# A change to a kernel

A Trainium2 kernel in raw Bass. Each change is traced through the code before it is run; then its result is given, and at the end why.

## The inputs

From the reference program:

~~~python
D_MODEL = 1024
BATCH = 1
SEQ = 512
DEPTH = 2
CHUNK = 64
LN_EPS = 1e-5
GMLP_HEADS = 4
GMLP_WIDTH = D_MODEL
GMLP_HEAD_DIM = GMLP_WIDTH // GMLP_HEADS
GMLP_BLOCK = 128
POOL_WINDOWS = (2, 4, 8, 16)
POOL_GROUPS = len(POOL_WINDOWS)
POOL_WIDTH = D_MODEL
POOL_GROUP_DIM = POOL_WIDTH // POOL_GROUPS
EVEN_IN = 3 * GMLP_WIDTH + 2 * POOL_WIDTH
EVEN_MIX = GMLP_WIDTH + POOL_WIDTH
MLA_HEADS = 16
MLA_NOPE = 128
MLA_ROPE = 64
MLA_V = 128
MLA_Q_RANK = 256
MLA_KV_RANK = 128
MLA_WIDTH = MLA_HEADS * MLA_V
ODD_IN = MLA_Q_RANK + MLA_KV_RANK + MLA_ROPE + MLA_WIDTH
ROPE_THETA = 10000.0
Q_BLOCK = 128
ATTN_SCALE = (MLA_NOPE + MLA_ROPE) ** -0.5
DEEPNORM_ALPHA = (2.0 * DEPTH) ** 0.25
DEEPNORM_BETA = (8.0 * DEPTH) ** -0.25
N_EVEN = (DEPTH + 1) // 2
N_ODD = DEPTH // 2
D_MIX = D_MODEL
D_RET = D_MIX // 2
D_SB = D_MIX - D_RET
RET_HEADS = 4
RET_HEAD_DIM = D_RET // RET_HEADS
SB_HEADS = 8
SB_HEAD_DIM = D_SB // SB_HEADS
ROPE_BASE = 10000.0
EPS = 1e-6
ADA_SCALE = 0.2
def setup_inputs(seed=0):
    out = dict(first_inputs(seed))
    for name, value in second_inputs(seed + 1).items():
        if name != "x":
            out[name + "_2"] = value
    return out
def setup_inputs(seed=0):
    import zlib
    import numpy as np
    out = dict(_drawn_inputs(seed))
    spreads = {}
    factors = {'ada_b': 8.0,
     'gmlp_norm_g': 8.0,
     'gmlp_norm_b': 8.0,
     'gmlp_bs': 8.0,
     'pool_b': 8.0,
     'pool_scale': 4.383,
     'mla_q_norm_g': 8.0,
     'mla_kv_norm_g': 8.0,
     'norm_g_2': 8.0,
     'b_ada_2': 3.576,
     'final_g_2': 2.809}
    for name, (base, spread) in spreads.items():
        noise = np.random.default_rng([zlib.crc32(name.encode()), seed]).standard_normal(out[name].shape)
        drawn = base * np.exp(spread * noise) if base else spread * noise
        out[name] = __import__('jax').numpy.asarray(drawn.astype(out[name].dtype))
    for name, factor in factors.items():
        out[name] = (out[name] * factor).astype(out[name].dtype)
    return out
~~~

## The kernel

This version passes the check below. Parts that the changes do not touch are left out, as marked.

~~~python
import itertools
from contextlib import ExitStack
import numpy as np
import concourse.bass as bass
from concourse import mybir
F32 = mybir.dt.float32
F32R = mybir.dt.float32r
I32 = mybir.dt.int32
ALU = mybir.AluOpType
ACT = mybir.ActivationFunctionType
AX = mybir.AxisListType
P = 128
D = 1024
S = 512
# ... lines 15 to 33 left out
HALF_BLOCKS = 4
ITEMS = 2 * HALF_BLOCKS + DC - HALF_BLOCKS
# ... lines 36 to 65 left out
def plan_steps():
# ... lines 67 to 112 left out
    def border(l, last):
        ln, both = l < 3, l == 2
# ... lines 115 to 122 left out
        def blocks(part):
            steps.append(dict(op="blocks" if l < 4 else "final", l=l, part=part))
# ... lines 125 to 127 left out
        s, rho = column_sums(0)
# ... lines 129 to 131 left out
        if both:
            steps.append(dict(op="stat_bcast", **rho))
            out_half(1, at[2], at[3])
        left = dict(s=s["stat"], rho=both and rho["stat"])
# ... lines 136 to 138 left out
        blocks(0)
        steps[-1].update(left)
        steps.append(dict(op="out_add", l=l - 1, last=last[-1:], half=1))
        blocks(1)
# ... lines 143 to 145 left out
        s, rho = column_sums(1)
        right = dict(s=s["stat"], rho=both and rho["stat"])
# ... lines 148 to 150 left out
        if both:
            steps.append(dict(op="fours", l=l, items=range(3, 4)))
            steps.append(dict(op="stat_bcast", **rho))
        if l < 4:
            steps.append(dict(op="fours", l=l, items=range({1: 3, 2: 4, 3: 2}[l], ITEMS)))
        blocks(2)
        steps[-1].update(right, left_rho=left["rho"])
# ... lines 158 to 190 left out
    steps.append(dict(op="mixb_split", part=range(6)))
    steps.append(dict(op="out_early"))
    pool_mm(3)
    steps.append(dict(op="mixb_split", part=(6, 7), T=T))
# ... lines 195 to 243 left out
    for l in (2, 3):
        base = 8 * (l - 2)
        norm = None
        for u in range(8):
# ... lines 248 to 280 left out
            if u == 7:
                steps.append(dict(op="mix_split", l=l, high=range(2), low=range(4)))
            chunk("VT", None, l=l, u=u, g=base + u, tmp=u >= SP_PAIRS, cast=u >= SP_PAIRS)
            after_tile(T)
            if u == 7:
                steps.append(dict(op="mix_split", l=l, high=range(2, 6), low=range(4, 6)))
# ... lines 287 to 289 left out
        def out_part(*part):
            steps.append(dict(op="out_part", l=l, T=T, C=C, part=part))
# ... lines 292 to 297 left out
        steps.append(dict(op="mix_split", l=l, high=(6,), low=(6,)))
# ... lines 299 to 305 left out
        steps.append(dict(op="mix_split", l=l, high=(7,), low=(7,)))
# ... lines 307 to 316 left out
def build(nc, wt, adat, colst, matst, rmatst, xt, pos, wst, bst, poolt, decayt, rot, out):
# ... lines 318 to 327 left out
    with ExitStack() as ctx:
        def sem(name):
            return ctx.enter_context(nc.semaphore(name))
# ... lines 331 to 390 left out
        sum1 = place("sum1", [P, S], F32)
# ... lines 392 to 476 left out
        bank = ctx.enter_context(nc.psum_tensor("bank", [P, 8, S], F32))
# ... lines 478 to 506 left out
        lower_done = sem("lower_done")
        seen_done = sem("seen_done")
        chunk_full = sem("chunk_full")
        chunk_taken = sem("chunk_taken")
        post_done = sem("post_done")
        val_done = sem("val_done")
        cast_done = sem("cast_done")
        cols_done = sem("cols_done")
        first_full = sem("first_full")
        first_cols = sem("first_cols")
        ada_half = sem("ada_half")
        h_t = sem("h_t")
        h_hi_done = sem("h_hi_done")
        h_v_done = sem("h_v_done")
        h_lo_done = sem("h_lo_done")
        left_full = sem("left_full")
        left_done = sem("left_done")
        x_new = sem("x_new")
        sums_done = sem("sums_done")
        last_sq = sem("last_sq")
        sq_part_done = sem("sq_part_done")
        gains_done = sem("gains_done")
        gain_part_done = sem("gain_part_done")
# ... lines 530 to 535 stand in the diff
        str_done = sem("str_done")
        stb_done = sem("stb_done")
        stb_scale = sem("stb_scale")
        v_var_done = sem("v_var_done")
        v_sd_done = sem("v_sd_done")
        rows_full = sem("rows_full")
        rb_done = sem("rb_done")
        ws_done = sem("ws_done")
        sv_full = sem("sv_full")
        sv_taken = sem("sv_taken")
        pad_done = sem("pad_done")
        mixb_hi_done = sem("mixb_hi_done")
        mixb_lo_done = sem("mixb_lo_done")
        ang_done = sem("ang_done")
        trig_done = sem("trig_done")
        sq_done = sem("sq_done")
        qk_val = sem("qk_val")
        qk_hi = sem("qk_hi")
        qk_lo = sem("qk_lo")
        fin_done = sem("fin_done")
        out_done = sem("out_done")
        sc_full = sem("sc_full")
        max_done = sem("max_done")
# ... lines 559 to 666 left out
        def cols_full(si):
            return sum(d["lhs"] != "derived" for d in stats[:si + 1])
        def split_with(T):
            if T in spare_tiles:
                return []
            if T + 1 in spare_tiles:
                return [T + 2]
            tiles = [T + 1] if T + 1 < NT else []
            return tiles + [T + 2] if T + 2 in spare_tiles else tiles
        LEFT, RIGHT, ALL = slice(0, S // 2), slice(S // 2, S), slice(0, S)
        HALVES = (LEFT, RIGHT)
        def columns(d):
            return slice(0, NB) if d["half"] is None else slice(2 * d["half"], 2 * d["half"] + 2)
        BLOCK = [(k, tok) for tok in HALVES for k in range(HALF_BLOCKS)] + [(k, ALL) for k in range(HALF_BLOCKS, DC)]
        MIX_ORDER = [4, 5, 6, 7, 0, 1, 2, 3]
        av_parts = av_both[:].rearrange("p b e (x r) -> p b (e x) r", r=64)
        av_high, av_low = av_parts[:, :, 0:4:3, :], av_parts[:, :, 1:3, :]
        H_T_BASE = {1: 0, 2: ITEMS, 3: 2 * ITEMS}
        RET_UNIT = [8 * (r // RH) + SP_PAIRS + r % RH for r in range(2 * RH)]
        HEAD_CHUNK = tile_done[head_tile - 1][1]
        stats = [d for d in steps if d["op"] == "stat_cols"]
        RET_INDEX = {d["stat"]: i for i, d in enumerate(d for d in stats if d["lhs"] == "ret2")}
# ... lines 689 to 694 stand in the diff
        kinds = [d for d in steps if d["op"] == "chunk"]
        Y_CHUNK = {d["g"]: d["C"] for d in kinds if d["kind"] == "Y" and d["e"] == 1}
        AG_CHUNK = {d["g"]: d["C"] for d in kinds if d["kind"] == "AG"}
        PAIRED = {d["C"] for d in kinds if (d["kind"], d.get("h"), d.get("c")) == ("V", 0, 0)}
        FOURS = {d["C"]: kinds[i:i + 4] for i, d in enumerate(kinds) if (d["kind"], d.get("n", d.get("u"))) in
                 (("QC", 0), ("AQ", 0))}
        IN_FOURS = {C + i for C in FOURS for i in range(4)}
        BORDER_FOUR = dict(zip((1, 2, 3), FOURS.values()))
        OUT0_FIRST = next(d for d in kinds if d["kind"] == "OUT0")
        OUT1_FIRST = next(d for d in kinds if d["kind"] == "OUT1")
        OUT1_EARLY = 6
        FIRST_TURN = {d["l"]: d for d in kinds if d["kind"] == "VT" and d["u"] == 0}
        OUT3_SECOND = next(d for d in kinds if d["kind"] == "OUT3" and d["n"] == 2)
        OUT3_EARLY = 4
        ENTRY_REDUX = next(d["C"] for d in kinds if d["kind"] == "redux" and d["units"] == GROUPS[3])
        QC_CHUNK = min(d["C"] for d in kinds if d["kind"] == "QC")
        XB_LAST = max(d["C"] for d in kinds if d["kind"] == "XB")
        SPLIT_POST = {d["C"]: d["post"] for d in kinds if d["kind"] in ("AQ", "AK", "VT") and d["u"] < SP_PAIRS}
        LAST_IN_HALVES = [d for d in kinds if d.get("halves")]
        HALF_COUNT = {d["C"]: i + 1 for i, d in enumerate(LAST_IN_HALVES)}
        CHUNK_BANK, RIGHT_BANK, BEFORE_IN_BANK, last_in = {}, {}, {}, {}
        for d in kinds:
# ... lines 717 to 745 left out
        before = None
# ... lines 747 to 756 left out
        def _(sp):
# ... lines 758 to 813 left out
            for half, tok in enumerate(HALVES):
                for n in range(DC):
                    sp.wait_ge(fin_done, DC * half + n + 1)
                    sp.dma_start(out[:, n, tok], outf[:, n, tok]).then_inc(out_done, 16)
            sp.wait_ge(out_done, 32 * DC)
        @block.tensor
        def _(pe):
# ... lines 821 to 848 left out
            def fours(l, items):
# ... lines 850 to 856 left out
                def product(d, k, tok, start, stop):
                    T, a = d["T"], k * HD + d["sub"] * P
                    return mm3(bank[:, CHUNK_BANK[d["C"]], tok], w_hi[wb[T]][:, a:a + P], w_lo[wb[T]][:, a:a + P],
                               h_hi[:, k, tok], h_lo[:, k, tok], start, stop)
                rounds = [j for j in items if BLOCK[j][0] < FOUR_ROUNDS]
                for j in rounds:
                    k, tok = BLOCK[j]
                    pe.wait_ge(h_lo_done, H_BASE[l] + j + 1)
                    for d in order:
# ... lines 866 to 872 left out
                        product(d, k, tok, j == 0, False)
                if ITEMS - 1 in items:
                    for d in four:
                        for k in range(FOUR_ROUNDS, DC):
                            pe.wait_ge(h_lo_done, H_BASE[l] + ITEMS - DC + k + 1)
# ... lines 878 to 880 left out
            def out_half(d):
                tok = HALVES[d["half"]]
                for c, k in d["pairs"]:
# ... lines 884 to 896 left out
                    dst = bank[:, (RIGHT_BANK if d["half"] else CHUNK_BANK)[C], tok]
                    ins = mm3(dst, w_hi[wb[T]][:, a:a + P], w_lo[wb[T]][:, a:a + P], rh[:, f_in, tok],
                              rl[:, f_in, tok], first, final)
# ... lines 900 to 908 left out
            def last_sums(l, half):
                blocks = (2 * half, 2 * half + 1)
# ... lines 911 to 917 left out
                for i, part in enumerate((sum2, sum1)):
                    for b in blocks:
                        pe.matmul(bank[:, 7, NB * i + b:NB * i + b + 1], part[:, b * P:(b + 1) * P], ones[:, 0:1],
# ... lines 921 to 927 left out
                for b in blocks:
# ... lines 929 to 931 left out
                for b in blocks:
# ... lines 933 to 954 left out
            def out_part(d):
                T, C = d["T"], d["C"]
                for i in d["part"]:
# ... lines 958 to 1166 left out
            for d in steps:
# ... lines 1168 to 1200 left out
                elif op == "out_part":
                    if d["l"] == 3 and d["part"] == (DC - 1,):
# ... lines 1203 to 1205 left out
                elif op == "stat_cols":
                    lhs, si = d["lhs"], d["stat"]
                    column = ones[:, 0:1]
                    blocks = [slice(b * P, (b + 1) * P) for b in range(NB)]
# ... lines 1210 to 1213 left out
                    elif lhs == "squares":
# ... lines 1215 to 1217 left out
                        for b in (2 * d["half"], 2 * d["half"] + 1):
                            pe.matmul(bank[:, 7, b:b + 1], sum2[:, blocks[b]], column, start=b == 0, stop=False,
                                      skip_group_check=True)
                        pe.wait_ge(last_sq, squares_counted(d["border"] - 1, d["half"]) - 1)
                        for b in (2 * d["half"], 2 * d["half"] + 1):
                            pe.matmul(bank[:, 7, b:b + 1], sum1[:, blocks[b]], column, start=False, stop=False,
                                      skip_group_check=True)
                        pe.wait_ge(last_sq, squares_counted(d["border"] - 1, d["half"]))
                        for b in (2 * d["half"], 2 * d["half"] + 1):
                            ins = pe.matmul(bank[:, 7, b:b + 1], sqr[:, blocks[b]], column, start=False, stop=True,
                                            skip_group_check=True)
                    else:
                        if lhs in ("q2", "kv2"):
                            pe.wait_ge(sq_done, 1 if lhs == "q2" else 2)
                        else:
                            r = RET_INDEX[si]
# ... lines 1234 to 1237 left out
                        for b in range(NB):
                            ins = pe.matmul(bank[:, 7, b:b + 1], src[:, blocks[b]], column, start=True, stop=True)
                    ins.then_inc(stc_done, 1)
                elif op == "stat_bcast":
                    pe.wait_ge(str_done, d["stat"] + 1)
                    columns = range(NB) if d["half"] is None else (2 * d["half"], 2 * d["half"] + 1)
                    if d["half"] == 1:
                        if d["border"] == 4:
                            pe.wait_ge(fin_done, DC)
                        elif d["border"] == 2 and d["lhs"] == "sums":
                            pe.wait_ge(ln_t, HALF_BLOCKS)
# ... lines 1249 to 1256 left out
                    ins.then_inc(stb_done, 1)
# ... lines 1258 to 1353 left out
        def _(act):
            link = chain(act, "act")
            def split_tile(T):
                n = early_columns(T)
                act.wait_ge(w_landed[wb[T]], landed[T])
                j = T - head_tile
                if 2 <= j < MH // 2:
                    act.wait_ge(ql_full, 2 * (j - 1))
                elif j == MH // 2:
                    act.wait_ge(v_full, 2 * (j - 1))
                else:
                    wait_tile_done(act, before_in[T])
                act.activation(w_hi[wb[T]][:, 0:n], w_raw[wb[T]][:, 0:n], ACT.Copy).then_inc(w_hi_done, 1)
            def split_late(T, c):
                act.wait_ge(v_full, 2 * (T - head_tile - 1))
                act.activation(w_hi[wb[T]][:, c], w_raw[wb[T]][:, c], ACT.Copy).then_inc(uv_hi_done, 1)
            def high(l, j):
                k, tok = BLOCK[j]
                t = x[:, k, tok] if l == 1 else tmp[:, j % 2, tok]
                act.wait_ge(h_t, H_T_BASE[l] + j + 1)
                act.activation(h_hi[:, k, tok], t, ACT.Identity, scale=h_scale[:, l, k:k + 1],
                               bias=h_shift[:, l, k:k + 1]).then_inc(h_hi_done, 1)
            def stream(k):
                j = k + HALF_BLOCKS
                act.wait_ge(h_v_done, H_BASE[1] + j + 1)
                act.wait_ge(h_hi_done, H_BASE[1] + j + 1)
                act.activation(x[:, k, :], x[:, k, :], ACT.Identity, scale=col("ln_g", k),
# ... lines 1381 to 1387 stand in the diff
                if part == 0:
                    act.wait_ge(cols_done, l)
                if l == 2:
                    if part == 0:
                        affine(0)
                        affine(1)
                        high(2, 0)
                        affine(2)
                    elif part == 1:
                        high(2, 1)
                        affine(3)
                        high(2, 2)
# ... lines 1400 to 1406 stand in the diff
                    return
                for j in (range(0, 3), range(3, HALF_BLOCKS), range(HALF_BLOCKS, ITEMS))[part]:
                    high(l, j)
                    if l == 1 and j >= 2 * HALF_BLOCKS:
                        k = 2 * (j - 2 * HALF_BLOCKS)
                        stream(k)
                        stream(k + 1)
            def split_heads(d):
                kind, src = d["kind"], bank[:, CHUNK_BANK[d["C"]], :]
                if kind == "VT":
                    wait_unit_out(act, d["g"] - 1)
                    ins = act.activation(av_high, src.rearrange("p (b e r) -> p b e r", b=NB, e=2), ACT.Copy)
                else:
                    wait_unit_scores(act, d["g"] - 1)
                    for e in range(2):
                        own, other = slice(64 * e, 64 * e + 64), slice(64 - 64 * e, P - 64 * e)
                        if kind == "AK":
                            ins = act.activation(k_both[own, e, :], src[own, :], ACT.Copy)
                        else:
                            act.activation(q_dup[own, e, :], src[own, :], ACT.Copy, scale=0.125)
                            ins = act.activation(q_dup[other, e, :], src[own, :], ACT.Copy, scale=0.125)
                ins.then_inc(chunk_taken, 1)
            def chunk(d):
# ... lines 1430 to 1447 left out
                func, scale, bias = ACT.Copy, 1.0, 0.0
# ... lines 1449 to 1484 left out
            act.activation(rmats[:, 0:3, :].rearrange("p a b -> p (a b)"), rmats_raw[:, 0:3 * P],
                           ACT.Copy).then_inc(masks_done, 1)
            v_count = 0
            for d in steps:
# ... lines 1489 to 1497 left out
                        act.activation(v_sd[:], v_mv[:, :, 1], ACT.Sqrt, bias=col("eps", 0)).then_inc(v_sd_done, 1)
                elif op == "stat_cols":
                    c = columns(d)
                    act.wait_ge(stv_done, d["stat"] + 1)
                    act.activation(st_sd[:, c], st_var[:, c], ACT.Sqrt,
                                   bias=eps_ln[:] if d["mean"] else eps_rho[:] if d["lhs"] == "derived" else
                                   col("eps", d["eps"])).then_inc(sts_done, 1)
                elif op == "h" and d["l"] == 0:
                    for k in range(DC):
                        act.wait_ge(first_cols, k // 4 + 1)
                        act.wait_ge(x_landed[k // 2], 16)
                        act.activation(h_hi[:, k, :], x[:, k, :], ACT.Identity, scale=h_scale[:, 0, k:k + 1],
                                       bias=h_shift[:, 0, k:k + 1]).then_inc(h_hi_done, 1)
                elif op == "out_add":
                    l, half = d["l"], d["half"]
                    tok = HALVES[half]
                    act.wait_ge(sums_done, l + 1)
                    for c in d["last"]:
                        if half == 0:
                            act.wait_ge(left_done, HALF_COUNT[c["C"]])
                        else:
                            act.wait_ge(post_done, c["post"])
                        dst = sqr if c["n"] == DC - 1 else sum1
                        act.activation(dst[:, tok], x[:, c["n"], tok], ACT.Square).then_inc(last_sq, 1)
                elif op == "blocks":
                    blocks(d["l"], d["part"])
                elif op == "mixb_split" and "T" in d:
                    for n in d["part"]:
                        act.wait_ge(post_done, post_of["Y", 0, n, 0])
                        act.activation(mixb_hi[:, n, :], park[:, n, :], ACT.Copy).then_inc(mixb_hi_done, 1)
                elif op == "trig":
                    act.wait_ge(ang_done, 1)
                    act.activation(sin1[:], ang[:, 1, :], ACT.Sin, scale=col("inv", 1)).then_inc(trig_done, 1)
                    act.wait_ge(ang_done, 2)
                    act.activation(cos1[:], ang[:, 2, :], ACT.Sin).then_inc(trig_done, 1)
                elif op == "head_entry":
                    act.wait_ge(qr_full, 1)
                    act.activation(qr_f[:], bank[:, 5, :], ACT.Copy).then_inc(qr_taken, 1)
                    act.wait_ge(qn_full, 1)
                    act.activation(qn_hi[:], bank[:, 7, :], ACT.Copy).then_inc(qn_hi_done, 1)
                    act.wait_ge(qr_val, 1)
                    for e in range(2):
                        r = slice(64 * e, 64 * e + 64)
                        act.activation(q_rot[0][e][r, :], rope_y[r, :], ACT.Copy).then_inc(qr_hi_done, 1)
                    act.wait_ge(ql_full, 1)
                    act.activation(ql_hi[:], bank[:, 7, :], ACT.Copy).then_inc(ql_hi_done, 1)
                    split_tile(splits_in(-1))
                elif op == "head":
                    t = d["h"]
                    here, ahead, before = 0 <= t < MH, t + 1 < MH, 0 <= t - 1 < MH
                    def exp(i):
# ... lines 1549 to 1557 left out
                    def copy_turned(i):
# ... lines 1559 to 1563 left out
                        act.activation(pT[:, 0:i + 1, i * P:(i + 1) * P],
                                       bank[:, bk, c0:c0 + (i + 1) * P].rearrange("p (a b) -> p a b", b=P),
                                       ACT.Copy).then_inc(t_taken, 1)
                    def copy_values(half):
# ... lines 1568 to 1571 left out
                        act.activation(v_tok[half][:].rearrange("p b d -> p (b d)"), bank[:, 5, :],
                                       ACT.Copy).then_inc(v_taken, 1)
                    def high_query():
                        act.wait_ge(qn_full, t + 2)
                        act.wait_ge(ql_full, t + 1)
                        act.activation(qn_hi[:], bank[:, 7, :], ACT.Copy).then_inc(qn_hi_done, 1)
                    T = splits_in(t)
                    def cast_rope(j):
# ... lines 1580 to 1582 left out
                        for e in range(2):
                            r = slice(64 * e, 64 * e + 64)
                            act.activation(q_rot[j % 2][e][r, :], rope_y[r, :], ACT.Copy).then_inc(qr_hi_done, 1)
# ... lines 1586 to 1597 left out
                    if rope_pair_at(t) is not None:
# ... lines 1599 to 1601 left out
                        act.activation(qr_f[:], bank[:, 5, :], ACT.Copy).then_inc(qr_taken, 1)
# ... lines 1603 to 1614 left out
                    if ahead and here:
                        act.wait_ge(ql_full, t + 2)
                        act.wait_ge(sc_full, NB * (t + 1))
                        act.activation(ql_hi[:], bank[:, 7, :], ACT.Copy).then_inc(ql_hi_done, 1)
# ... lines 1619 to 1630 left out
                elif op == "att_scores":
                    r = RH * (d["l"] - 2) + d["u"] - SP_PAIRS
                    for i in range(3):
                        n = (S, S, 2 * P)[i]
                        act.wait_ge(rs_val, 3 * r + i + 1)
                        act.activation(sp_hi[:, i, 0:n], sp_f[:, i, 0:n], ACT.Copy).then_inc(rs_hi_done, 1)
                elif op == "mix_split":
                    l = d["l"]
                    act.wait_ge(chunk_full, AG_CHUNK[8 * (l - 2) + 7] + 1)
                    for i in d["high"]:
                        k = MIX_ORDER[i]
                        act.wait_ge(mixf_done, 8 * (l - 2) + i + 1)
                        act.activation(h_hi[:, k, :], mixf[:, k, :], ACT.Copy).then_inc(m_hi_done, 1)
                elif op == "att_out" and d["u"] < SP_PAIRS:
                    act.wait_ge(ao_full, SP_PAIRS * (d["l"] - 2) + d["u"] + 1)
                    act.activation(o_other[0:64, :], bank[64:P, 2, :], ACT.Copy).then_inc(ao_other, 1)
                    act.activation(o_other[64:P, :], bank[0:64, 3, :], ACT.Copy).then_inc(ao_other, 1)
                elif op == "att_mid":
                    u, l = d["u"], d["l"]
                    if u < SP_PAIRS:
                        s = SP_PAIRS * (l - 2) + u
                        for i in range(5):
                            act.wait_ge(turned_full, 5 * s + i + 1)
                            act.activation(sp_hi[:, i, :], bank[:, 2 + i, :], ACT.Copy).then_inc(a_hi_done, 1)
# ... lines 1655 to 1661 left out
        def _(dve):
            link = chain(dve, "dve")
            def split_tile(T):
                n = early_columns(T)
                dve.wait_ge(w_hi_done, T + 1)
                dve.tensor_tensor(w_lo[wb[T]][:, 0:n], w_raw[wb[T]][:, 0:n], f(w_hi[wb[T]][:, 0:n]),
                                  ALU.subtract).then_inc(w_lo_done, 1)
            def split_late(T, c):
                dve.wait_ge(uv_hi_done, T - head_tile - 1)
                dve.tensor_tensor(w_lo[wb[T]][:, c], w_raw[wb[T]][:, c], f(w_hi[wb[T]][:, c]),
                                  ALU.subtract).then_inc(uv_lo_done, 1)
# ... lines 1673 to 1729 left out
            def chunk(d):
# ... lines 1731 to 1750 left out
                elif kind == "V":
# ... lines 1752 to 1763 left out
                    for i in range(2):
                        ins = dve.tensor_scalar(vn[:, h % 2, 2 * c + i, :], t[:, i * HD:(i + 1) * HD],
                                                v_mv[:, i, 0:1], v_rs[:, i:i + 1], ALU.subtract, ALU.mult)
# ... lines 1767 to 1769 left out
                elif kind == "Z":
# ... lines 1771 to 1773 left out
                    ins = dve.tensor_tensor(mixa_lo[:, n, :], park[:, n, :], f(mixa_hi[:, n, :]), ALU.subtract)
                elif kind == "XB":
# ... lines 1776 to 1790 left out
                    ins = dve.scalar_tensor_tensor(pooled[:, g % 2, n % 2, :], cur[:, PAD:], 1.0 / win,
                                                   src[:, PAD:], ALU.mult, ALU.subtract)
# ... lines 1793 to 1804 left out
                elif kind in ("OUT2", "OUT3"):
                    if n == 0:
                        dve.wait_ge(x_new, DC + ITEMS)
# ... lines 1808 to 1810 left out
                elif kind == "VT" and d["u"] < SP_PAIRS:
                    ins = dve.tensor_tensor(av_low, bank[:, CHUNK_BANK[C], :].rearrange("p (b e r) -> p b e r", b=NB, e=2),
                                            f(av_high), ALU.subtract)
                elif kind in ("AQ", "AK") and d["u"] < SP_PAIRS:
                    for e in range(2):
                        own, other = slice(64 * e, 64 * e + 64), slice(64 - 64 * e, P - 64 * e)
                        if kind == "AK":
                            ins = dve.tensor_tensor(k_both[other, e, :], bank[own, CHUNK_BANK[C], :], f(k_both[own, e, :]),
                                                    ALU.subtract)
                        else:
                            ins = dve.scalar_tensor_tensor(q_low[own, e, :], bank[own, CHUNK_BANK[C], :], 0.125,
                                                           f(q_dup[own, e, :]), ALU.mult, ALU.subtract)
                elif kind in ("AQ", "AK"):
# ... lines 1824 to 1828 left out
                    ins = dve.tensor_tensor(lo, rot_y[:], f(hi), ALU.subtract)
                elif kind == "VT":
                    dve.wait_ge(cast_done, d["cast"] + 1)
                    ins = dve.tensor_tensor(av_lo[:].rearrange("p b r -> p (b r)"), t,
                                            f(av_hi[:].rearrange("p b r -> p (b r)")), ALU.subtract)
                ins.then_inc(post_done, 1)
            def out_add(d):
                l, half = d["l"], d["half"]
                tok = HALVES[half]
                for c in d["last"]:
                    C, n = c["C"], c["n"]
                    if half == 0:
                        dve.wait_ge(left_full, HALF_COUNT[C])
                    else:
                        dve.wait_ge(chunk_full, C + 1)
                    dve.wait_ge(post_done, (c if half else d["last"][0])["post"] - 1)
                    g = 8 * (3 * l + 2) + n
                    weight = gate[:, l, n:n + 1] if l < 2 else mod[:, g:g + 1]
                    dst = (RIGHT_BANK if half else CHUNK_BANK)[C]
                    dve.scalar_tensor_tensor(x[:, n, tok], bank[:, dst, tok], weight, x[:, n, tok], ALU.mult,
                                             ALU.add).then_inc(post_done if half else left_done, 1)
            def low(l, j):
                k, tok = BLOCK[j]
                dve.wait_ge(h_hi_done, H_BASE[l] + j + 1)
                dve.wait_ge(h_v_done, H_BASE[l] + j + 1)
                dve.tensor_tensor(h_lo[:, k, tok], tmp[:, 2 + j % 2, tok], f(h_hi[:, k, tok]),
                                  ALU.subtract).then_inc(h_lo_done, 1)
            def plain(l, j, si):
                k, tok = BLOCK[j]
                if j in (0, HALF_BLOCKS):
                    dve.wait_ge(stb_scale, 2 * l - 1 + (j > 0))
                link(dve.tensor_tensor(x[:, k, tok], x[:, k, tok], bank[:, 6, tok], ALU.mult))
                if j in (0, HALF_BLOCKS):
# ... lines 1862 to 1867 stand in the diff
                    dve.wait_ge(stb_done, si + 1)
                if l == 2:
                    dve.wait_ge(x_new, DC + j + 1)
                dve.tensor_tensor(tmp[:, j % 2, tok], x[:, k, tok], bank[:, 4 if l == 2 else 6, tok],
                                  ALU.mult).then_inc(h_t, 1)
            def blocks(d):
                l, part, si, rho = d["l"], d["part"], d["s"], d["rho"]
                if l == 2 and part == 0:
                    plain(2, 0, si)
                    derived_root(rho)
                    plain(2, 1, si)
                    scaled(2, 0, rho)
                    plain(2, 2, si)
                    low(2, 0)
                elif l == 2 and part == 1:
                    scaled(2, 1, rho)
                    plain(2, 3, si)
                    low(2, 1)
                    scaled(2, 2, rho)
                elif l == 2:
                    low(2, 2)
                    scaled(2, 3, d["left_rho"])
# ... lines 1890 to 1900 stand in the diff
                    dve.memset(f(q_low[64:P, 0, :]), 0.0)
                    dve.memset(f(q_low[0:64, 1, :]), 0.0)
                else:
                    turn = plain if l == 1 else scaled
                    if part == 0:
                        turn(l, 0, si)
                        turn(l, 1, si)
                        low(l, 0)
                        turn(l, 2, si)
                    elif part == 1:
                        low(l, 1)
                        turn(l, 3, si)
                        low(l, 2)
                    else:
                        low(l, 3)
                        turn(l, 4, si)
                        for j in range(5, ITEMS):
                            turn(l, j, si)
                            low(l, j - 1)
                        low(l, ITEMS - 1)
            def final(d):
                half = d["part"] // 2
                tok = HALVES[half]
                dve.wait_ge(stb_done, d["s"] + 1)
                for n in (range(5), range(5, DC), range(DC))[d["part"]]:
                    dve.scalar_tensor_tensor(outf[:, n, tok], x[:, n, tok], col("final_g", n), bank[:, 6, tok],
                                             ALU.mult, ALU.mult).then_inc(fin_done, 1)
            def h_low(k):
                dve.wait_ge(h_hi_done, k + 1)
                dve.wait_ge(h_v_done, k + 1)
                dve.tensor_tensor(h_lo[:, k, :], tmp[:, 2 + k % 2, :], f(h_hi[:, k, :]),
                                  ALU.subtract).then_inc(h_lo_done, 1)
# ... lines 1933 to 1951 left out
            def statistics(d):
                si, w, c = d["stat"], 1.0 / d["width"], columns(d)
                def held(i):
                    return bank[:, 7, NB * i + c.start:NB * i + c.stop]
                dve.wait_ge(stc_done, cols_full(si))
# ... lines 1957 to 1964 left out
                if d["mean"]:
# ... lines 1966 to 1968 left out
                    dve.tensor_tensor(var, var, sq, ALU.subtract).then_inc(stv_done, 1)
                    if d["border"] == 2:
                        dve.scalar_tensor_tensor(p, mean, gain_sum[:, 1:2], held(3), ALU.mult, ALU.add)
                        link(dve.scalar_tensor_tensor(u, mean, gain_sum[:, 0:1], held(2), ALU.mult, ALU.subtract))
# ... lines 1973 to 1976 left out
                dve.wait_ge(sts_done, si + 1)
# ... lines 1978 to 1982 left out
            def derived_root(si):
                c = columns(stats[si])
                dve.wait_ge(sts_done, si + 1)
                dve.reciprocal(st_rho[:, c], st_sd[:, c]).then_inc(str_done, 1)
            def angles():
# ... lines 1988 to 1992 left out
                for dst, turn, more in ((a1, 0.0, 0.0), (a2, 0.25, HALF_PI)):
                    link(dve.tensor_scalar(rope_t[:], a0, INV_2PI, turn, ALU.mult, ALU.add))
                    link(dve.tensor_scalar(rope_t[:], rope_t[:], ROUND, None, ALU.add))
                    link(dve.tensor_scalar(rope_t[:], rope_t[:], ROUND, None, ALU.subtract))
# ... lines 1997 to 2015 left out
            def rope_low(j, e):
# ... lines 2017 to 2019 left out
                dve.tensor_tensor(rot[other, :], rope_y[r, :], f(rot[r, :]), ALU.subtract).then_inc(qr_lo_done, 1)
            def head(t):
# ... lines 2022 to 2024 left out
                def low_query():
                    dve.wait_ge(qn_hi_done, t + 2)
                    dve.tensor_tensor(qn_lo[:], bank[:, 7, :], f(qn_hi[:]), ALU.subtract).then_inc(qn_lo_done, 1)
# ... lines 2028 to 2051 left out
                if ahead and here:
                    dve.wait_ge(ql_hi_done, t + 2)
                    dve.tensor_tensor(ql_lo[:], bank[:, 7, :], f(ql_hi[:]), ALU.subtract).then_inc(ql_lo_done, 1)
# ... lines 2055 to 2081 left out
            for d in steps:
# ... lines 2083 to 2119 left out
                elif op == "mixb_split":
                    for n in d["part"]:
                        dve.wait_ge(mixb_hi_done, n + 1)
                        dve.tensor_tensor(mixb_lo[:, n, :], park[:, n, :], f(mixb_hi[:, n, :]),
                                          ALU.subtract).then_inc(mixb_lo_done, 1)
# ... lines 2125 to 2139 left out
                elif op == "blocks":
                    blocks(d)
# ... lines 2142 to 2170 left out
                elif op == "q_norm":
                    dve.wait_ge(stb_done, d["s"] + 1)
# ... lines 2173 to 2175 left out
                    for c in range(2):
                        dve.wait_ge(qk_hi, c + 1)
                        dve.tensor_tensor(qc_lo[:, c, :], qkv[:, c, :], f(qc_hi[:, c, :]),
                                          ALU.subtract).then_inc(qk_lo, 1)
                elif op == "kv_norm":
                    dve.wait_ge(stb_done, d["s"] + 1)
# ... lines 2182 to 2185 left out
                    dve.tensor_tensor(kv_lo[:], kv_f[:], f(kv_hi[:]), ALU.subtract).then_inc(qk_lo, 1)
                elif op == "k_rope":
                    rope(qkv[:, 3, :], cos1[:], sin1[:], rope_t[:], rope_y[:], 32, qk_val)
                    dve.wait_ge(qk_hi, 4)
                    dve.tensor_tensor(kr_lo[:], rope_y[:], f(kr_hi[:]), ALU.subtract).then_inc(qk_lo, 1)
                elif op == "head_entry":
# ... lines 2192 to 2194 left out
                    dve.tensor_tensor(qn_lo[:], bank[:, 7, :], f(qn_hi[:]), ALU.subtract).then_inc(qn_lo_done, 1)
# ... lines 2196 to 2198 left out
                    dve.tensor_tensor(ql_lo[:], bank[:, 7, :], f(ql_hi[:]), ALU.subtract).then_inc(ql_lo_done, 1)
# ... lines 2200 to 2228 left out
                elif op == "att_scores":
# ... lines 2230 to 2241 left out
                    for i in range(3):
                        n = (S, S, 2 * P)[i]
                        dve.wait_ge(rs_hi_done, 3 * r + i + 1)
                        dve.tensor_tensor(sp_lo[:, i, 0:n], sp_f[:, i, 0:n], f(sp_hi[:, i, 0:n]),
                                          ALU.subtract).then_inc(rs_lo_done, 1)
                elif op == "att_mid" and d["u"] < SP_PAIRS:
                    s = SP_PAIRS * (d["l"] - 2) + d["u"]
                    dve.wait_ge(turned_full, 5 * (s + 1))
                    for i in range(5):
                        dve.wait_ge(a_hi_done, 5 * s + i + 1)
                        dve.tensor_tensor(sp_lo[:, i, :], bank[:, 2 + i, :], f(sp_hi[:, i, :]),
                                          ALU.subtract).then_inc(a_lo_done, 1)
# ... lines 2254 to 2263 left out
                elif op == "ret_norm":
                    k = d["u"] - SP_PAIRS
                    g = 8 * (d["l"] - 2) + d["u"]
                    dve.wait_ge(stb_done, d["s"] + 1)
# ... lines 2268 to 2271 left out
                elif op == "mix_split":
                    l = d["l"]
                    for i in d["low"]:
                        k = MIX_ORDER[i]
                        dve.wait_ge(m_hi_done, DC * (l - 2) + i + 1)
                        dve.tensor_tensor(h_lo[:, k, :], mixf[:, k, :], f(h_hi[:, k, :]),
                                          ALU.subtract).then_inc(m_lo_done, 1)
                elif op == "late_low":
                    for t in split_with(d["T"]):
                        split_tile(t)
                    if d["ada"]:
                        ada_pieces(d["T"])
                elif op == "final":
                    final(d)
        @block.gpsimd
        def _(pool):
            link = chain(pool, "pool")
            def cast(dst, src):
                return pool.tensor_scalar(dst, src, 1.0, None, ALU.mult)
            def sums(n, mean):
                if mean:
                    if n == 0:
                        link(pool.tensor_scalar(sum1[:], x[:, 0, :], 1.0, None, ALU.mult))
                    else:
                        link(pool.tensor_tensor(sum1[:], sum1[:], x[:, n, :], ALU.add))
                if n == 0:
                    link(pool.tensor_tensor(sum2[:], x[:, 0, :], x[:, 0, :], ALU.mult))
                else:
                    link(pool.tensor_tensor(sqr[:], x[:, n, :], x[:, n, :], ALU.mult))
                    ins = pool.tensor_tensor(sum2[:], sum2[:], sqr[:], ALU.add)
                    if n == (DC - 2 if mean else DC - 3):
# ... lines 2303 to 2308 stand in the diff
            pool.tensor_scalar(strict, f(upper), -1.0, 1.0, ALU.mult, ALU.add).then_inc(lower_done, 1)
            for d in steps:
                op = d["op"]
                if op in ("att_scores", "att_scores2") and d["u"] < SP_PAIRS:
                    s = SP_PAIRS * (d["l"] - 2) + d["u"]
                    if s == 0 and op == "att_scores":
                        pool.wait_ge(lower_done, 1)
                    for t in range(3) if op == "att_scores" else range(3, 5):
                        at = sorted(c0 // P + i for _, i, c0 in Z_TILES[t])
                        blocks = beta[:, t, :].rearrange("p (b r) -> p b r", r=P)
                        blocks = blocks[:, at[0]:at[-1] + 1:max(at[-1] - at[0], 1), :]
                        pool.wait_ge(keep_done, 5 * s + t + 1)
                        pool.tensor_tensor(blocks, blocks, strict.unsqueeze(1).broadcast_to([P, len(at), P]),
                                           ALU.mult).then_inc(seen_done, 1)
                if op == "chunk":
                    kind, C, l = d["kind"], d["C"], d.get("l", 0)
                    if "cast" in d and d.get("u", SP_PAIRS) >= SP_PAIRS:
                        if "val" in d:
                            pool.wait_ge(val_done, d["val"] + 1)
                        else:
                            pool.wait_ge(chunk_taken, taken(C + 1))
                        t = tmp[:, d["m"] % 4, :]
                        if kind == "Z":
# ... lines 2332 to 2339 left out
                    if kind[:3] == "OUT" and not d.get("halves"):
                        pool.wait_ge(post_done, d["post"])
                        sums(d["n"], l < 2)
                elif op == "att_out" and d["u"] < SP_PAIRS:
                    pool.wait_ge(ao_sum, 2 * (SP_PAIRS * (d["l"] - 2) + d["u"] + 1))
                    pool.wait_ge(chunk_taken, taken(AG_CHUNK[d["g"]] + 1))
                    pool.tensor_tensor(mixf[:, RH + d["u"], :], o_sum[:], ag[:, d["g"] % 2, :],
                                       ALU.mult).then_inc(mixf_done, 1)
                elif op == "mixb_split":
                    pool.wait_ge(chunk_full, XB_LAST + 1)
                    for n in () if "T" in d else d["part"]:
                        pool.wait_ge(post_done, post_of["Y", 0, n, 0])
                        cast(mixb_hi[:, n, :], park[:, n, :]).then_inc(mixb_hi_done, 1)
                elif op == "h" and d["l"] == 0:
                    for k in range(DC):
                        pool.wait_ge(first_cols, k // 4 + 1)
                        pool.wait_ge(x_landed[k // 2], 16)
                        if k >= 2:
                            pool.wait_ge(h_lo_done, k - 1)
                        pool.tensor_scalar(tmp[:, 2 + k % 2, :], x[:, k, :], h_scale[:, 0, k:k + 1],
                                           h_shift[:, 0, k:k + 1], ALU.mult, ALU.add).then_inc(h_v_done, 1)
                elif op == "blocks":
                    l = d["l"]
# ... lines 2363 to 2368 stand in the diff
                        if j >= 2:
                            pool.wait_ge(h_lo_done, H_BASE[l] + j - 1)
                        pool.tensor_scalar(tmp[:, 2 + j % 2, tok], t, h_scale[:, l, k:k + 1],
                                           h_shift[:, l, k:k + 1], ALU.mult, ALU.add).then_inc(h_v_done, 1)
                elif op == "q_norm":
                    for c in range(2):
                        pool.wait_ge(qk_val, c + 1)
                        cast(qc_hi[:, c, :], qkv[:, c, :]).then_inc(qk_hi, 1)
                elif op == "kv_norm":
                    pool.wait_ge(qk_val, 3)
                    cast(kv_hi[:], kv_f[:]).then_inc(qk_hi, 1)
                elif op == "k_rope":
                    pool.wait_ge(qk_val, 4)
                    cast(kr_hi[:], rope_y[:]).then_inc(qk_hi, 1)
                elif op == "head":
                    t = d["h"]
                    if 0 <= t - 2 < MH:
                        pool.wait_ge(o_taken, t - 1)
                        cast(mixc_hi[:, t - 2, :], sz[:, t - 2, :]).then_inc(mc_hi_done, 1)
                        pool.wait_ge(mc_hi_done, t - 1)
                        pool.tensor_tensor(mixc_lo[:, t - 2, :], sz[:, t - 2, :], f(mixc_hi[:, t - 2, :]),
                                           ALU.subtract).then_inc(mc_lo_done, 1)
                    if rope_pair_at(t) is not None:
# ... lines 2392 to 2498 left out
~~~

## The check

Each version is built for the chip and then run in the instruction-level simulator with its race detector on. The run must end, and the outputs must be finite and agree with the reference within bounds. A version can fail by a data race, a semaphore race, a deadlock, NaN or inf, wrong values, a read of memory that it has not written, or a refusal by the build. The simulator fills memory that was never written with NaN and refuses most reads of bytes that still belong to an earlier tile. The race detector takes semaphore waits and drains, with what follows from them, as order. Queue order serves between TensorE's matmuls and transposes, except in the row-tile case below; on another engine it does not order a compute instruction's write after an earlier compute instruction's read, whatever the distance. It also counts as data races, when nothing orders them, two engines on one PSUM bank and 32-partition quadrant, reads included; two matmuls from different row tiles of one tiling mode into one bank and quadrant; and two Pool instructions in which different Q7 cores both read or both write the same 16 partitions, the cores being counted from each operand's start partition. A wait on an engine's compute instruction covers its earlier compute instructions. Most reads of SBUF or PSUM bytes last written under another tensor's name are refused, padding included.

## Change 1, to the kernel above

~~~diff
--- before.py
+++ after.py
@@ -530,6 +530,9 @@
         gain_full = sem("gain_full")
         gain_sum_done = sem("gain_sum_done")
         ln_t = sem("ln_t")
+        mr_copied = sem("mr_copied")
+        ln_scaled = sem("ln_scaled")
+        ln_moved = sem("ln_moved")
         stc_done = sem("stc_done")
         stv_done = sem("stv_done")
         sts_done = sem("sts_done")
@@ -689,6 +692,7 @@
         RET_STAT = {i: s for s, i in RET_INDEX.items()}
         LEFT_STAT = {(d["border"], d["lhs"]): d["stat"] for d in stats if d["half"] == 0}
         H_BASE = {0: 0, 1: DC, 2: DC + ITEMS, 3: DC + 2 * ITEMS}
+        FIRST_MOVED = 6
         X_NEW = {1: 0, 2: DC}
         def squares_counted(l, half):
             return 2 * l + half + 1 if l < 2 else 4 * l - 2 + 2 * half
@@ -1381,7 +1385,10 @@
                                bias=col("ln_b", k)).then_inc(x_new, 1)
             def affine(j):
                 k, tok = BLOCK[j]
-                act.wait_ge(ln_t, j + 1)
+                if j < FIRST_MOVED:
+                    act.wait_ge(ln_t, j + 1)
+                else:
+                    act.wait_ge(ln_moved, j - FIRST_MOVED + 1)
                 act.activation(x[:, k, tok], x[:, k, tok], ACT.Identity, scale=col("ln_g", DC + k),
                                bias=col("ln_b", DC + k)).then_inc(x_new, 1)
             def blocks(l, part):
@@ -1400,7 +1407,11 @@
                     else:
                         high(2, 3)
                         affine(4)
-                        for j in range(5, ITEMS):
+                        act.wait_ge(ln_t, FIRST_MOVED)
+                        act.activation(sum1[:], bank[:, 5, :], ACT.Copy).then_inc(mr_copied, 1)
+                        affine(5)
+                        high(2, 4)
+                        for j in range(FIRST_MOVED, ITEMS):
                             affine(j)
                             high(2, j - 1)
                         high(2, ITEMS - 1)
@@ -1862,6 +1873,9 @@
                     dve.wait_ge(stb_done, si + 1)
                 dve.tensor_tensor(x[:, k, tok], x[:, k, tok], bank[:, 5, tok],
                                   ALU.subtract).then_inc(h_t if l == 1 else ln_t, 1)
+            def lifted(j):
+                k, tok = BLOCK[j]
+                dve.tensor_tensor(x[:, k, tok], x[:, k, tok], bank[:, 6, tok], ALU.mult).then_inc(ln_scaled, 1)
             def scaled(l, j, si):
                 k, tok = BLOCK[j]
                 if j in (0, HALF_BLOCKS):
@@ -1890,11 +1904,12 @@
                     plain(2, 4, si)
                     derived_root(rho)
                     low(2, 3)
-                    for j in range(5, ITEMS):
-                        plain(2, j, si)
+                    plain(2, 5, si)
+                    scaled(2, 4, rho)
+                    for j in range(FIRST_MOVED, ITEMS):
+                        lifted(j)
+                        low(2, j - 2)
                         scaled(2, j - 1, rho)
-                        if j >= 6:
-                            low(2, j - 2)
                     low(2, ITEMS - 2)
                     scaled(2, ITEMS - 1, rho)
                     low(2, ITEMS - 1)
@@ -2303,6 +2318,12 @@
                         ins.then_inc(sums_done, 1)
                     else:
                         link(ins)
+            def moved(j):
+                k, tok = BLOCK[j]
+                if j == FIRST_MOVED:
+                    pool.wait_ge(mr_copied, 1)
+                pool.wait_ge(ln_scaled, j - FIRST_MOVED + 1)
+                pool.tensor_tensor(x[:, k, tok], x[:, k, tok], sum1[:, tok], ALU.subtract).then_inc(ln_moved, 1)
             pool.wait_ge(const_in, 16)
             pool.tensor_tensor(upper, ident, strict, ALU.add).then_inc(upper_done, 1)
             pool.wait_ge(upper_done, 1)
@@ -2363,6 +2384,8 @@
                     if d["part"] == 0:
                         pool.wait_ge(cols_done, l)
                     for j in (range(0, 3), range(3, HALF_BLOCKS), range(HALF_BLOCKS, ITEMS))[d["part"]]:
+                        if l == 2 and FIRST_MOVED <= j + 1 < ITEMS:
+                            moved(j + 1)
                         k, tok = BLOCK[j]
                         t = x[:, k, tok] if l == 1 else tmp[:, j % 2, tok]
                         pool.wait_ge(h_t, H_T_BASE[l] + j + 1)
~~~

### Trace

1. The diff, in its order.
- Three semaphores are added: `mr_copied`, `ln_scaled`, `ln_moved`.
- `FIRST_MOVED = 6` is added.
- ACT `affine(j)` waits on `ln_moved >= j - 5` for j >= 6, and on `ln_t` before that.
- ACT `blocks`, l == 2, last part: a copy of `bank[:, 5, :]` into `sum1` goes before `affine(5)`, `high(2, 4)` follows, and the loop starts at 6.
- DVE gets `lifted(j)`: x times bank 6, incrementing `ln_scaled`.
- DVE `blocks`, last part: `plain(2, 5)`, `scaled(2, 4)`, then lifted/low/scaled for j = 6..11.
- Pool gets `moved(j)`: x minus `sum1`, incrementing `ln_moved`.
- The Pool block loop calls `moved(j + 1)` before item j.

2. Indices. `ITEMS = 2 * HALF_BLOCKS + DC - HALF_BLOCKS` is 12 with DC = 8. `BLOCK` gives items 0..3 as k = 0..3 LEFT, 4..7 as k = 0..3 RIGHT, and 8..11 as k = 4..7 ALL. The moved items are 6 and 7 (RIGHT) and 8..11 (full width). On Pool, `FIRST_MOVED <= j + 1 < ITEMS` holds for j = 5..10, so `moved` runs for 6..11, six times. All six fall in part 2, whose range is 4..11. DVE runs `lifted` for the same six, and ACT waits `ln_moved` 1..6. The counts agree.

3. Arithmetic. `plain` for l == 2 multiplies by bank 6, then subtracts bank 5. `lifted` does the multiply; `moved` subtracts `sum1[:, tok]`, an fp32 copy of bank 5. The operations and their order are unchanged. `affine`, with gain and bias, still follows. Values match provided the copy holds both halves of the mean term.

4. Is bank 5 complete at the copy? ACT does `act.wait_ge(ln_t, FIRST_MOVED)`, that is 6. The sixth increment is the end of `plain(2, 5)`, after `plain(2, 4)` met `dve.wait_ge(stb_done, si + 1)` for the right half. The left half was used by items 0..3 and must survive for the ALL items in the old code too. Both halves are present.

5. Can ACT's read of bank 5 meet another engine there? After `plain(2, 5)`, DVE reads bank 6 in `lifted` and bank 4 in `scaled` (`4 if l == 2 else 6`). `low` reads SBUF only. So no DVE access to bank 5 remains, and `ln_t` 6 orders the earlier ones before the copy. On PE, the right-half broadcast is behind `stb_done`. The old code read bank 5 until item 11, so the rho broadcast and the four accumulating chunks had to keep clear of it for longer than the new version needs. A later reuse of bank 5 by a chunk after the last product of `fours` follows `h_lo_done` for item 11, which depends on `ln_moved`, hence on `mr_copied`. The Trainium skill's PSUM page says that two engines on one bank and quadrant collide, reads included; these waits keep them apart.

6. Is `sum1` free to be overwritten? Its earlier writers are Pool's `sums`, and its readers are PE's `last_sums` with `(sum2, sum1)`. For border 2 the right-half sums feed `stc_done`, then DVE `statistics`, then the broadcast and `stb_done`, which `plain(2, 4)` waited on. ACT's wait on `ln_t` 6 therefore comes after those PE reads. Pool's earlier accumulation precedes PE's reads. `out_add` on ACT takes `last[-1:]`, and for n = DC - 1 its target is `sqr`, so it does not claim `sum1` for border 2.

7. Who next writes `sum1`? `sums(d["n"], l < 2)` is called with mean False for layers 2 and 3, so Pool does not. ACT's `out_add` squares in layer 2 may. By then ACT has waited `ln_moved` 6 in `affine(11)`, so Pool's last read is ordered before it. The copy writes the whole `[P, S]` tensor under its own name, so no stale or unwritten bytes are read. Whether `place` overlays something on `sum1` lies in lines left out. The memsets of `q_low` come after `low(2, 11)` in any case, hence after every `moved`.

8. Does the cycle of four waits stall? First trips:
- DVE: `plain(4)`, `derived_root`, `low(3)`, `plain(5)` take `ln_t` to 6. `low(3)` needs `high(2, 3)` and Pool item 3, both of which precede the new waits.
- ACT: `affine(4)` on `ln_t` 5, the copy, `affine(5)`, then `high(2, 4)`, which waits for `scaled(4)`.
- DVE: `scaled(4)` waits `x_new` DC + 5, given by `affine(4)`; then `lifted(6)` gives `ln_scaled` 1.
- Pool: item 4 after `scaled(4)`, then `moved(6)` on `mr_copied` 1 and `ln_scaled` 1, giving `ln_moved` 1.
- DVE: `low(4)` after `high(4)` and item 4; `scaled(5)` after `affine(5)`.
- ACT: `affine(6)` on `ln_moved` 1, then `high(5)`.

This trip closes.

9. Middle trip, j = 8. DVE `lifted(8)` needs nothing new. `low(6)` needs `high(6)`, which follows `affine(7)`, which needs `moved(7)`, which needs `lifted(7)` from the previous trip and Pool item 5. Pool item 6 needs `scaled(6)`, issued in trip 7, and `h_lo_done` for item 4, issued in trip 6. `scaled(7)` needs `affine(7)`. No arrow points at a later DVE instruction.

10. Last trip, j = 11: `lifted(11)`, `low(9)`, `scaled(10)`. Pool: item 9 after `moved(10)`, then `moved(11)`, then items 10 and 11. ACT: `affine(11)` on `ln_moved` 6, `high(10)`, `high(11)`. DVE: `low(10)`, `scaled(11)` on `x_new` DC + 12, `low(11)`. Everything drains.

11. Do the `tmp` slots still hold? `scaled(j - 1)` writes slot `(j - 1) % 2`, last read by `high` and Pool for item j - 3. `low(j - 3)` ran one trip earlier and waited both `h_hi_done` and `h_v_done` for that item. For `scaled(4)`, `low(2)` and `low(3)` precede. Item 8, full width, overwrites what item 6 (and the left item 2) left in slot 0: `low(6)` ran in trip 8, before `scaled(8)` in trip 9. On Pool, `tmp[:, 2 + j % 2]` keeps its `H_BASE[l] + j - 1` wait.

12. Does x change hands safely? For one block, DVE `lifted` is waited by Pool through `ln_scaled`, Pool by ACT through `ln_moved`, and ACT by DVE `scaled` through `x_new`. In-place use inside one instruction is element by element. Earlier PE and Pool reads of x are behind the statistics that `plain(4)` waited for. The old pair needed `link` because one engine did both steps; the cross-engine wait replaces it.

13. Legality. `moved` touches only SBUF, as GpSimd requires; each core stays on its own partitions. `lifted` has one PSUM input, within the Trainium skill's limit for VectorE. ACT reads PSUM and writes fp32 SBUF.

14. Other waits on `ln_t`, which now stops at 6: the printed PE wait is `HALF_BLOCKS`, 4, and the ACT waits are at most 6. A wait in the omitted lines cannot be seen. Each new semaphore has one incrementing engine. Three more must fit among the 256 on the core, of which some are reserved; the total is not visible.

15. Weighing. No printed line yields a fault. The riskiest access is ACT's copy of bank 5 over `sum1`, closed by `act.wait_ge(ln_t, FIRST_MOVED)`, which follows both PE's last read of `sum1` and DVE's last read of bank 5. The forecast is a pass, with residual doubt only over omitted lines.

Verdict before the run: it passes the check (chance of passing: 88 in 100).

### Result

The version passed the check. It also gave the right result on a Trainium2 chip.

## Why change 1 passed

A near version failed with a data race:

~~~text
PsumBankConflict: PSUM bank conflict (core 0): DVE READ(bank) and the earlier Activation READ(bank) both use PSUM bank 5, partitions 0-31, and nothing orders them: the earlier instruction is Activation instruction #404 and engine DVE is only synchronized with Activation instructions through #401.
Prior Instruction I-9405 : ACT Activation wait:S[stb_done]>=7 out=[dt.float32@sum1_99_set:[[512, 128], [1, 512]]] in=[dt.float32@bank_set+2560:[[4096, 128], [1, 512]], 0, 1, 0] func=ActivationFunctionType.Copy  update:S[mr_copied]++1
[cut]
~~~

From that version to this one:

~~~diff
--- before.py
+++ after.py
@@ -1392,5 +1392,5 @@
                 act.activation(x[:, k, tok], x[:, k, tok], ACT.Identity, scale=col("ln_g", DC + k),
                                bias=col("ln_b", DC + k)).then_inc(x_new, 1)
-            def blocks(l, part, si):
+            def blocks(l, part):
                 if part == 0:
                     act.wait_ge(cols_done, l)
@@ -1407,7 +1407,7 @@
                     else:
                         high(2, 3)
-                        act.wait_ge(stb_done, si + 1)
+                        affine(4)
+                        act.wait_ge(ln_t, FIRST_MOVED)
                         act.activation(sum1[:], bank[:, 5, :], ACT.Copy).then_inc(mr_copied, 1)
-                        affine(4)
                         affine(5)
                         high(2, 4)
@@ -1532,5 +1532,5 @@
                         act.activation(dst[:, tok], x[:, c["n"], tok], ACT.Square).then_inc(last_sq, 1)
                 elif op == "blocks":
-                    blocks(d["l"], d["part"], d["s"])
+                    blocks(d["l"], d["part"])
                 elif op == "mixb_split" and "T" in d:
                     for n in d["part"]:
~~~

The riskiest new access is ACT's copy of `bank[:, 5, :]` into `sum1`. DVE also reads bank 5, in the subtract that ends `plain(2, 4)` and `plain(2, 5)`. The PSUM page counts two engines on one bank and quadrant as a collision, reads included.

`act.wait_ge(ln_t, FIRST_MOVED)` keeps them apart. The sixth `ln_t` increment is the subtract of `plain(2, 5)`, DVE's last read of bank 5 at this border: `lifted` reads bank 6 and `scaled` bank 4. The same wait places the copy after the `stb_done` wait in `plain(2, 4)`, so the right-half mean is there.

The near version waited `act.wait_ge(stb_done, si + 1)`, which the message shows as `S[stb_done]>=7`. That shows the broadcast has been written, but says nothing of DVE's reads in `plain(2, 4)` and `plain(2, 5)`. The message names Activation #404, the copy with `mr_copied`, against a later DVE READ of bank 5, with DVE synchronized only through #401. The DVE instruction is not named, but synchronization through only #401 fits the subtract of `plain(2, 4)`: before `plain(2, 5)`, `low(2, 3)` waits for `high(2, 3)`, the Activation instruction just ahead of the copy. The passing version also moves `affine(4)` ahead of the copy, so that block's work does not queue behind the longer wait.

The trace in hindsight. The forecast was right. Steps 4 and 5 decided it: `ln_t` at 6 follows DVE's last bank 5 read.

Step 11 is false in one detail: "`low(j - 3)` ran one trip earlier". The loop issues `low(2, j - 2)` before `scaled(2, j - 1, rho)`, so `low(j - 3)` came one trip earlier, but for j = 6 it is `low(3)`, which ran before the loop, ahead of `plain(2, 5)`. The ordering it needed still holds.

Steps 6 and 7 rest partly on left-out lines: the body of `last_sums`, the rest of `statistics` and what `place` overlays. Step 14 left unseen `ln_t` waits and the semaphore total open. The pass settles these for the simulator; the chip gave the right result too.

To carry over. When a copy of a PSUM bank moves to another engine, check that it is ordered, before or after, with each of the other engine's reads of the same bank and quadrant, and not only with the write that filled it.
